# Newton refinement on VectorE of the reciprocal square roots behind the row norms and the per-head norms

A Trainium2 kernel in raw Bass, reviewed for correctness before it was run.

## The reference

~~~python
import math
import jax, jax.numpy as jnp
from jax import lax
import numpy as np
D_MODEL = 1024
BATCH = 1
SEQ = 256
DEPTH = 2
HEAD_DIM = 64
SB_HEADS = 8
DIFF_HEADS = 4
SB_WIDTH = SB_HEADS * HEAD_DIM
DIFF_QK_WIDTH = DIFF_HEADS * 2 * HEAD_DIM
DIFF_VDIM = 2 * HEAD_DIM
DIFF_WIDTH = DIFF_HEADS * DIFF_VDIM
MIX_WIDTH = SB_WIDTH + DIFF_WIDTH
QKV_WIDTH = 3 * SB_WIDTH + 2 * DIFF_QK_WIDTH + DIFF_WIDTH
SPLITS = [SB_WIDTH, 2 * SB_WIDTH, 3 * SB_WIDTH,
          3 * SB_WIDTH + DIFF_QK_WIDTH, 3 * SB_WIDTH + 2 * DIFF_QK_WIDTH]
Q_BLOCK = 128
N_BUCKETS = 32
MAX_DISTANCE = 128
D_FF_DENSE = 2816
N_EXPERTS = 8
TOP_K = 2
D_FF_EXPERT = 3584
MOE_BLOCK = 128
N_DENSE = (DEPTH + 1) // 2
N_MOE = DEPTH // 2
NORM_EPS = 1e-6
kernel_name = "hybrid_stickbreak_diffattn_moe"
def rms_norm(x, g):
    xf = x.astype(jnp.float32)
    y = xf * lax.rsqrt(jnp.mean(xf * xf, axis=-1, keepdims=True) + NORM_EPS)
    return (y * g.astype(jnp.float32)).astype(x.dtype)
def t5_causal_bucket(n):
    max_exact = N_BUCKETS // 2
    nf = jnp.maximum(n, 1).astype(jnp.float32)
    large = max_exact + (jnp.log(nf / max_exact) / math.log(MAX_DISTANCE / max_exact)
                         * (N_BUCKETS - max_exact)).astype(jnp.int32)
    large = jnp.minimum(large, N_BUCKETS - 1)
    return jnp.where(n < max_exact, n, large)
def stick_breaking_attention(q, k, v):
    S = q.shape[1]
    scale = HEAD_DIM ** -0.5
    outs = []
    for blk in range(S // Q_BLOCK):
        q0 = blk * Q_BLOCK
        kl = q0 + Q_BLOCK
        z = jnp.einsum('bqhd,bkhd->bhqk', q[:, q0:kl], k[:, :kl]).astype(jnp.float32) * scale
        t_pos = q0 + jnp.arange(Q_BLOCK)[:, None]
        s_pos = jnp.arange(kl)[None, :]
        mask = s_pos < t_pos
        log_stay = jnp.where(mask, jax.nn.log_sigmoid(-z), 0.0)
        between = lax.cumsum(log_stay, axis=3, reverse=True) - log_stay
        a = jnp.where(mask, jnp.exp(jax.nn.log_sigmoid(z) + between), 0.0)
        outs.append(jnp.einsum('bhqk,bkhd->bqhd', a.astype(v.dtype), v[:, :kl]))
    return jnp.concatenate(outs, axis=1)
def differential_attention(q, k, v, bias_by_dist, lam):
    S = q.shape[1]
    scale = HEAD_DIM ** -0.5
    outs = []
    for blk in range(S // Q_BLOCK):
        q0 = blk * Q_BLOCK
        kl = q0 + Q_BLOCK
        z = jnp.einsum('bqhcd,bkhcd->bhcqk', q[:, q0:kl], k[:, :kl]).astype(jnp.float32) * scale
        dist = (q0 + jnp.arange(Q_BLOCK)[:, None]) - jnp.arange(kl)[None, :]
        bias = jnp.take(bias_by_dist, jnp.maximum(dist, 0), axis=0)
        z = z + jnp.transpose(bias, (2, 0, 1))[None, :, None]
        z = jnp.where(dist >= 0, z, -jnp.inf)
        p = jax.nn.softmax(z, axis=-1)
        w = p[:, :, 0] - lam * p[:, :, 1]
        outs.append(jnp.einsum('bhqk,bkhe->bqhe', w.astype(v.dtype), v[:, :kl]))
    return jnp.concatenate(outs, axis=1)
def swiglu(h, w_gate, w_up, w_down):
    return (jax.nn.silu(h @ w_gate) * (h @ w_up)) @ w_down
def moe_swiglu(h, router_w, w_gate, w_up, w_down):
    B, S, D = h.shape
    n = B * S
    xf = h.reshape(n, D)
    logits = jnp.dot(xf.astype(jnp.float32), router_w.astype(jnp.float32))
    top_logit, top_idx = lax.top_k(logits, TOP_K)
    gates = jax.nn.softmax(top_logit, axis=-1)
    n_assign = n * TOP_K
    expert_ids = top_idx.reshape(-1)
    token_ids = jnp.arange(n_assign, dtype=jnp.int32) // TOP_K
    order = jnp.argsort(expert_ids)
    sorted_exp = expert_ids[order]
    sorted_tok = token_ids[order]
    sorted_gate = gates.reshape(-1)[order]
    counts = jnp.bincount(expert_ids, length=N_EXPERTS)
    starts = jnp.cumsum(counts) - counts
    padded = (counts + MOE_BLOCK - 1) // MOE_BLOCK * MOE_BLOCK
    pad_ends = jnp.cumsum(padded)
    pad_starts = pad_ends - padded
    dest = pad_starts[sorted_exp] + (jnp.arange(n_assign, dtype=jnp.int32) - starts[sorted_exp])
    n_blocks = -(-n_assign // MOE_BLOCK) + N_EXPERTS
    cap = n_blocks * MOE_BLOCK
    buf = jnp.zeros((cap, D), xf.dtype).at[dest].set(xf[sorted_tok])
    block_exp = jnp.minimum(
        jnp.searchsorted(pad_ends, jnp.arange(n_blocks, dtype=jnp.int32) * MOE_BLOCK, side='right'),
        N_EXPERTS - 1)
    def expert_block(args):
        xb, e = args
        return swiglu(xb, w_gate[e], w_up[e], w_down[e])
    yb = lax.map(expert_block, (buf.reshape(n_blocks, MOE_BLOCK, D), block_exp))
    y = yb.reshape(cap, D)[dest] * sorted_gate[:, None].astype(xf.dtype)
    out = jax.ops.segment_sum(y, sorted_tok, num_segments=n)
    return out.reshape(B, S, D)
def setup_inputs(seed: int = 0) -> dict:
    key = jax.random.key(seed)
    ks = jax.random.split(key, 24)
    f32 = jnp.float32
    nrm = lambda k, shape, s: jax.random.normal(k, shape, f32) * s
    gain = lambda k, shape: 1.0 + 0.02 * jax.random.normal(k, shape, f32)
    return {
        "x": jax.random.normal(ks[0], (BATCH, SEQ, D_MODEL), f32),
        "w_in": nrm(ks[1], (DEPTH, D_MODEL, QKV_WIDTH), D_MODEL ** -0.5),
        "w_out": nrm(ks[2], (DEPTH, MIX_WIDTH, D_MODEL), MIX_WIDTH ** -0.5),
        "attn_norm": gain(ks[3], (DEPTH, D_MODEL)),
        "ffn_norm": gain(ks[4], (DEPTH, D_MODEL)),
        "sb_out_norm": gain(ks[5], (DEPTH, HEAD_DIM)),
        "diff_subln": gain(ks[6], (DEPTH, DIFF_VDIM)),
        "lambda_q1": nrm(ks[7], (DEPTH, HEAD_DIM), 0.1),
        "lambda_k1": nrm(ks[8], (DEPTH, HEAD_DIM), 0.1),
        "lambda_q2": nrm(ks[9], (DEPTH, HEAD_DIM), 0.1),
        "lambda_k2": nrm(ks[10], (DEPTH, HEAD_DIM), 0.1),
        "rel_bias": nrm(ks[11], (N_BUCKETS, DIFF_HEADS), 0.5),
        "dense_w_gate": nrm(ks[12], (N_DENSE, D_MODEL, D_FF_DENSE), D_MODEL ** -0.5),
        "dense_w_up": nrm(ks[13], (N_DENSE, D_MODEL, D_FF_DENSE), D_MODEL ** -0.5),
        "dense_w_down": nrm(ks[14], (N_DENSE, D_FF_DENSE, D_MODEL), D_FF_DENSE ** -0.5),
        "router_w": nrm(ks[15], (N_MOE, D_MODEL, N_EXPERTS), D_MODEL ** -0.5),
        "expert_w_gate": nrm(ks[16], (N_MOE, N_EXPERTS, D_MODEL, D_FF_EXPERT), D_MODEL ** -0.5),
        "expert_w_up": nrm(ks[17], (N_MOE, N_EXPERTS, D_MODEL, D_FF_EXPERT), D_MODEL ** -0.5),
        "expert_w_down": nrm(ks[18], (N_MOE, N_EXPERTS, D_FF_EXPERT, D_MODEL), D_FF_EXPERT ** -0.5),
        "final_norm": gain(ks[19], (D_MODEL,)),
    }
def reference(x, w_in, w_out, attn_norm, ffn_norm, sb_out_norm, diff_subln,
              lambda_q1, lambda_k1, lambda_q2, lambda_k2, rel_bias,
              dense_w_gate, dense_w_up, dense_w_down, router_w,
              expert_w_gate, expert_w_up, expert_w_down, final_norm):
    B, S, _ = x.shape
    bias_by_dist = rel_bias.astype(jnp.float32)[t5_causal_bucket(jnp.arange(S, dtype=jnp.int32))]
    for i in range(DEPTH):
        h = rms_norm(x, attn_norm[i])
        proj = jnp.einsum('bsd,de->bse', h, w_in[i])
        sb_q, sb_k, sb_v, df_q, df_k, df_v = jnp.split(proj, SPLITS, axis=-1)
        sb = stick_breaking_attention(sb_q.reshape(B, S, SB_HEADS, HEAD_DIM),
                                      sb_k.reshape(B, S, SB_HEADS, HEAD_DIM),
                                      sb_v.reshape(B, S, SB_HEADS, HEAD_DIM))
        sb = rms_norm(sb, sb_out_norm[i]).reshape(B, S, SB_WIDTH)
        lambda_init = 0.8 - 0.6 * math.exp(-0.3 * i)
        lam = (jnp.exp(jnp.sum(lambda_q1[i].astype(jnp.float32) * lambda_k1[i].astype(jnp.float32)))
               - jnp.exp(jnp.sum(lambda_q2[i].astype(jnp.float32) * lambda_k2[i].astype(jnp.float32)))
               + lambda_init)
        df = differential_attention(df_q.reshape(B, S, DIFF_HEADS, 2, HEAD_DIM),
                                    df_k.reshape(B, S, DIFF_HEADS, 2, HEAD_DIM),
                                    df_v.reshape(B, S, DIFF_HEADS, DIFF_VDIM),
                                    bias_by_dist, lam)
        df = (rms_norm(df, diff_subln[i]) * (1.0 - lambda_init)).reshape(B, S, DIFF_WIDTH)
        x = x + jnp.einsum('bse,ed->bsd', jnp.concatenate([sb, df], axis=-1), w_out[i])
        h2 = rms_norm(x, ffn_norm[i])
        if i % 2 == 0:
            j = i // 2
            x = x + swiglu(h2, dense_w_gate[j], dense_w_up[j], dense_w_down[j])
        else:
            j = i // 2
            x = x + moe_swiglu(h2, router_w[j], expert_w_gate[j], expert_w_up[j], expert_w_down[j])
    return rms_norm(x, final_norm)
_drawn_inputs = setup_inputs
def setup_inputs(seed=0):
    import zlib
    import numpy as np
    out = dict(_drawn_inputs(seed))
    spreads = {}
    factors = {'lambda_q2': 3.016, 'final_norm': 2.843}
    for name, (base, spread) in spreads.items():
        noise = np.random.default_rng([zlib.crc32(name.encode()), seed]).standard_normal(out[name].shape)
        drawn = base * np.exp(spread * noise) if base else spread * noise
        out[name] = __import__('jax').numpy.asarray(drawn.astype(out[name].dtype))
    for name, factor in factors.items():
        out[name] = (out[name] * factor).astype(out[name].dtype)
    return out
~~~

## The kernel before

This version passed the check below.

Parts that the change does not touch are left out, as marked.

~~~python
from contextlib import ExitStack
import math
import numpy as np
import concourse.bass as bass
from concourse import mybir
F32 = mybir.dt.float32
F32R = mybir.dt.float32r
BF16 = mybir.dt.bfloat16
I32 = mybir.dt.int32
ALU = mybir.AluOpType
ACT = mybir.ActivationFunctionType
AX = mybir.AxisListType
P = 128
D = 1024
S = 256
TT = S // P
KT = D // P
DEPTH = 2
SB_HEADS, DF_HEADS, HD = 8, 4, 64
HALF = SB_HEADS * HD
QKV = 6 * HALF
FD = 2816
FE = 3584
NE = 8
EPS = 1e-6
CH = 512
N_BUCKETS, MAX_DISTANCE = 32, 128
MASKED = -1.0e30
PIECE = 2048
RAW = 6
SPL = 3
D_FULL = FD // CH
D_REST = FD - D_FULL * CH
FT = FD // P
E_CH = FE // CH
PROJ = 12
WOUT = 4
DENSE_GU = 4 * D_FULL + 2
DENSE_DN = FD * D // (P * PIECE)
LAYER1 = PROJ + WOUT + DENSE_GU + DENSE_DN
MOE0 = LAYER1 + PROJ + WOUT
PER_BLOCK = 6 * E_CH
MAX_BLOCKS = S * 2 // P + NE - 1
TAB = MAX_BLOCKS + 1
NOT_CHOSEN = 1000.0
PAIRS = SB_HEADS // 2
ZW = 3 * P
STEPS = DF_HEADS * TT
SIGN = -2 ** 31
C_ID, C_NTRI, C_NONE, C_TRIS, C_ONE, C_IOTA = (P * i for i in range(6))
C_REV = 6 * P
C_E = C_REV + NE
C_LE = C_E + NE
C_B = C_LE + NE * NE
C_OH = C_B + TAB
C_MASKED = C_OH + 384
C_FLIP = C_MASKED + DF_HEADS
C_END = C_FLIP + P
CONSTS = C_OH
def constants():
# ... lines 61 to 83 left out
    c[N_BUCKETS, C_MASKED:C_MASKED + DF_HEADS] = MASKED
    return c
def lambda_init(layer):
    return 0.8 - 0.6 * math.exp(-0.3 * layer)
def build(nc, x, w_in, w_out, attn_norm, ffn_norm, sb_out_norm, diff_subln, lambda_q1, lambda_k1,
          lambda_q2, lambda_k2, rel_bias, dense_w_gate, dense_w_up, dense_w_down, router_w,
          expert_w_gate, expert_w_up, expert_w_down, final_norm, consts, out):
    with ExitStack() as ctx:
        def sb(name, shape, dt=F32, stack=ctx):
            return stack.enter_context(nc.sbuf_tensor(name, shape, dt))
        def sem(name):
            return ctx.enter_context(nc.semaphore(name))
        raw = sb("raw", [P, RAW, PIECE])
        w_hi = sb("w_hi", [P, SPL, PIECE], F32R)
        w_lo = sb("w_lo", [P, SPL, PIECE], F32R)
        xs = sb("xs", [P, TT, D])
        aT_hi = sb("aT_hi", [P, KT, S], F32R)
        aT_lo = sb("aT_lo", [P, KT, S], F32R)
        hn = sb("hn", [P, TT, D])
        sq = sb("sq", [P, TT * HALF])
        gain = sb("gain", [P, 2, D])
        g_sb = sb("g_sb", [P, DEPTH, HD])
        g_df = sb("g_df", [P, DEPTH, 2 * HD])
        cst = sb("cst", [P, CONSTS])
        eps = sb("eps", [P, 1])
        row_ss, row_ln, row_rstd = sb("row_ss", [P, TT]), sb("row_ln", [P, TT]), sb("row_rstd", [P, TT])
        head_ss, head_ln, head_rstd = sb("head_ss", [P, 16]), sb("head_ln", [P, 16]), sb("head_rstd", [P, 16])
        nlam = sb("nlam", [P, DEPTH])
        bias = sb("bias", [P, DF_HEADS, S])
        ps = ctx.enter_context(nc.psum_tensor("ps", [P, 8, 512], F32))
        with ExitStack() as phase:
            def sp_(name, shape, dt=F32):
                return sb(name, shape, dt, phase)
            qk_sb = sp_("qk_sb", [P, 8, S])
            qk_df = sp_("qk_df", [P, 8, S])
            v_sb = sp_("v_sb", [P, TT, HALF])
            v_df = sp_("v_df", [P, TT, HALF])
            ab = sp_("ab", [P, 2, 2, ZW])
            spl = sp_("spl", [P, 2, 2, ZW])
            zb = sp_("zb", [P, 4, 2, S])
            bias_up = zb[:, 0:2].rearrange("p a c k -> p (a c) k")
            wT = sp_("wT", [P, 2, S])
            mx = sp_("mx", [P, 3, 2])
            es = sp_("es", [P, 3, 2])
            rr = sp_("rr", [P, TT, DF_HEADS, 2])
            r0s = sp_("r0s", [P, TT, DF_HEADS])
            scl = sp_("scl", [P, TT, DF_HEADS])
            coef = sp_("coef", [P, 3, 1])
            with ExitStack() as early:
                lam_in = sb("lam_in", [P, 4, DEPTH, HD], F32, early)
                lam_pr = sb("lam_pr", [P, 2, DEPTH, HD], F32, early)
                lam_s = sb("lam_s", [P, 2, DEPTH], F32, early)
                lam_e = sb("lam_e", [P, 2, DEPTH], F32, early)
                lam_d = sb("lam_d", [P, DEPTH], F32, early)
                bkt = sb("bkt", [N_BUCKETS + 1, 384 + DF_HEADS], F32, early)
                vrow = sb("vrow", [DF_HEADS, 384], F32, early)
                flip = sb("flip", [P, P], F32, early)
            att = sp_("att", [P, 2, 2, ZW])
            wd = sp_("wd", [P, 2, S])
        with ExitStack() as phase:
            hT_hi = sb("hT_hi", [P, FT, S], F32R, phase)
            hT_lo = sb("hT_lo", [P, FT, S], F32R, phase)
        with ExitStack() as phase:
            def se(name, shape, dt=F32):
                return sb(name, shape, dt, phase)
            rT = se("rT", [P, KT, S])
            rw = se("rw", [P, KT, NE])
# ... lines 151 to 180 left out
            xe_lo = se("xe_lo", [P, KT, P], F32R)
            rows3 = se("rows3", [P, 3, TT, D], BF16)
            onehot = se("onehot", [P, TT, P], BF16)
            hot32 = se("hot32", [P, TT, P])
            onehotT = se("onehotT", [P, TT, P], F32R)
            he_hi = se("he_hi", [P, 4, P], F32R)
            he_lo = se("he_lo", [P, 4, P], F32R)
            ye_hi = se("ye_hi", [P, D], F32R)
            ye_lo = se("ye_lo", [P, D], F32R)
            sil = se("sil", [P, 2, CH])
            hid = se("hid", [P, 2, CH])
        scratch = nc.dram_tensor("bias_scratch", (DF_HEADS, 384), F32, kind="Internal").ap()
        ident = cst[:, C_ID:C_ID + P]
        neg_tri = cst[:, C_NTRI:C_NTRI + P]
        neg_one = cst[:, C_NONE:C_NONE + P]
        iota = cst[:, C_IOTA:C_IOTA + P]
        raw_in = [sem(f"raw_in{i}") for i in range(RAW)]
        hi_ready, lo_ready, piece_used = sem("hi_ready"), sem("lo_ready"), sem("piece_used")
        x_in = [sem("x_in0"), sem("x_in1")]
        cst_in, small_in, lam_ld, bkt_in = (sem(n) for n in ("cst_in", "small_in", "lam_ld", "bkt_in"))
        rw_in = sem("rw_in")
        gain_first, gain_in = sem("gain_first"), [sem("gain_in0"), sem("gain_in1")]
        x_done, tile0_done = [sem("x_done0"), sem("x_done1")], sem("tile0_done")
        eps_done, row_rstd_done = sem("eps_done"), sem("row_rstd_done")
        ss_done, head_sums, head_rstd_done, sb_rows = (sem(n) for n in ("ss_done", "head_sums", "head_rstd_done", "sb_rows"))
        rows_done = [sem("rows_done0"), sem("rows_done1")]
        t_done, t_hi, t_lo = sem("t_done"), sem("t_hi"), sem("t_lo")
        proj_saved, proj_saved2 = sem("proj_saved"), sem("proj_saved2")
        z_done, absz_done, ln_done, sp_done, spm_done, tri_done, a_done, am_done, pv_done = (
            sem(n) for n in ("z_done", "absz_done", "ln_done", "sp_done", "spm_done", "tri_done", "a_done", "am_done", "pv_done"))
        z0_done, zd0_done, v_df_saved = sem("z0_done"), sem("zd0_done"), sem("v_df_saved")
        sbo_saved = sem("sbo_saved")
        zd_done, mx_done, e_done, w_done, wt_done, wt_saved, pvd_done = (
            sem(n) for n in ("zd_done", "mx_done", "e_done", "w_done", "wt_done", "wt_saved", "pvd_done"))
        lam_sum, lam_exp, nlam_done = sem("lam_sum"), sem("lam_exp"), sem("nlam_done")
        vrow_mm, vrow_done, scratch_done, bias_in = sem("vrow_mm"), sem("vrow_done"), sem("scratch_done"), sem("bias_in")
        bias_mm, bias_done = sem("bias_mm"), sem("bias_done")
        silu_done, hid_done, hT_hi_done, hT_lo_done = (
            sem(n) for n in ("silu_done", "hid_done", "hT_hi_done", "hT_lo_done"))
        rT_done, lg_done, gap_done, ge_done, chosen_done, pos_done, tab_done = (
            sem(n) for n in ("rT_done", "lg_done", "gap_done", "ge_done", "chosen_done", "pos_done", "tab_done"))
        part_done, rest_done = sem("part_done"), sem("rest_done")
        ga_done, ga_hi, ga_lo = sem("ga_done"), sem("ga_hi"), sem("ga_lo")
        esilu_done, ehid_done, et_done, eh_hi, eh_lo = (
            sem(n) for n in ("esilu_done", "ehid_done", "et_done", "eh_hi", "eh_lo"))
        y_hi, y_lo = sem("y_hi"), sem("y_lo")
        sc_done, sc_added = [sem("sc_done0"), sem("sc_done1")], [sem("sc_added0"), sem("sc_added1")]
        hot_t, hot_saved, hot_ready = (sem(n) for n in ("hot_t", "hot_saved", "hot_ready"))
        out_rows, out_sent = sem("out_rows"), sem("out_sent")
        dve_chain, act_chain = sem("dve_chain"), sem("act_chain")
        win_v = [w_in[l].rearrange("(k p) n -> p k n", p=P) for l in range(DEPTH)]
        wout_v = [w_out[l].rearrange("(k p) n -> p k n", p=P) for l in range(DEPTH)]
# ... lines 233 to 238 left out
        def halves(view, col):
            return [view[:, 4 * h:4 * h + 4, col:col + CH] for h in range(2)]
        sources = []
        for l in range(DEPTH):
# ... lines 243 to 252 left out
        def expert_pieces():
            order = []
            for c in range(E_CH + 1):
                if c < E_CH:
                    order += [("gate", c, 0), ("gate", c, 1), ("up", c, 0), ("up", c, 1)]
                if c > 0:
                    order += [("down", c - 1, 0), ("down", c - 1, 1)]
            return order
        ORDER = expert_pieces()
        assert len(ORDER) == PER_BLOCK and PER_BLOCK % RAW == 0 and PER_BLOCK % SPL == 0
        AT = {k: i for i, k in enumerate(ORDER)}
        ROUNDS = PER_BLOCK // RAW
        def landed(n, b=None):
            return 16 * (n // RAW + 1) if b is None else b * (16 * ROUNDS) + 16 * (n // RAW + 1)
        def nth(n, b=None):
            return n if b is None else b * PER_BLOCK + n
        def split_hi(act, n, b=None):
            act.wait_ge(raw_in[n % RAW], landed(n, b))
# ... lines 271 to 279 left out
        def _(sp):
            for t in range(TT):
                sp.dma_start(xs[:, t, :], x[0, t * P:t * P + P, :]).then_inc(x_in[t], 16)
            def load(n, src, b=None):
                if n >= RAW:
# ... lines 285 to 289 left out
            def load_block(b, e):
                for i, (kind, c, h) in enumerate(ORDER):
# ... lines 292 to 295 left out
                    load(MOE0 + i, src.rearrange("e p k n -> (e p) k n"), b)
            load_block(0, slice(0, 1))
            sp.wait_ge(tab_done, 1)
            blocks = sp.value_load(nbi[0:1, 0:1], min_val=4, max_val=MAX_BLOCKS)
            with sp.Fori(1, blocks) as b:
                load_block(b, bass.ds(sp.value_load(ebi[0:1, bass.ds(b, 1)], min_val=0, max_val=NE - 1), 1))
            for t in range(TT):
                sp.wait_ge(out_rows, t + 1)
                sp.dma_start(out[0, t * P:t * P + P, :], hn[:, t, :]).then_inc(out_sent, 16)
            sp.wait_ge(out_sent, 16 * TT)
        @block.gpsimd
        def _(pool):
# ... lines 308 to 326 left out
            def causal(tile, parity):
                for h in range(2):
                    v = tile[:, parity, h].rearrange("p (a q) -> p a q", q=P)[:, 0:3:2, :]
                    last = nc.gpsimd.affine_select(out=v, in_=v, compare_op=ALU.is_gt, fill=0.0, base=0,
                                                   pattern=[[0, 2], [1, P]], channel_multiplier=-1)
                return last
            for l in range(DEPTH):
                for g in range(PAIRS):
# ... lines 335 to 344 left out
                for t in range(TT):
                    h = hn[:, t, 0:HALF].rearrange("p (h d) -> p h d", d=HD)
                    nc.gpsimd.tensor_tensor(h, h, g_sb[:, l, :].unsqueeze(1).to_broadcast([P, SB_HEADS, HD]),
                                            ALU.mult).then_inc(sb_rows, 1)
                if l == 0:
                    pool.wait_ge(rows_done[1], 3)
# ... lines 351 to 354 left out
        def _(pe):
            def mm3(o, s_hi, s_lo, m_hi, m_lo, start, stop):
                pe.matmul(o, s_hi, m_hi, start=start, stop=False, skip_group_check=True)
                pe.matmul(o, s_hi, m_lo, start=False, stop=False, skip_group_check=True)
                return pe.matmul(o, s_lo, m_hi, start=False, stop=stop, skip_group_check=True)
            def piece(n, b=None):
                pe.wait_ge(lo_ready, nth(n + 1, b))
# ... lines 362 to 647 left out
            scatter(1, 0)
        @block.scalar
        def _(act):
            act.dma_start(gain[:, 0, :], attn_norm[0].partition_broadcast(P)).then_inc(gain_first, 16)
            act.dma_start(cst[:], consts[:, 0:CONSTS]).then_inc(cst_in, 16)
            steps = [0]
            def link(ins):
                steps[0] += 1
                ins.then_inc(act_chain, 1)
                act.wait_ge(act_chain, steps[0])
            def copy(dst, src, scale=1.0):
                return nc.scalar.activation(dst, src, ACT.Copy, scale=scale)
            def both(banks):
                return banks.rearrange("p a s -> p (a s)")
            def inverse_root(dst, ln, sums, size):
                link(nc.scalar.activation(ln, sums, ACT.Ln, scale=1.0 / size, bias=eps[:, 0:1]))
                return nc.scalar.activation(dst, ln, ACT.Exp, scale=-0.5)
            def row_norms(m):
                for t in range(TT):
                    if m == 0:
                        act.wait_ge(x_in[t], 16)
                    else:
                        act.wait_ge(x_done[t], m)
                    one = slice(t, t + 1)
                    link(nc.scalar.activation(sq[:, :], xs[:, t, :], ACT.Square, accum_out=row_ss[:, one]))
                    inverse_root(row_rstd[:, one], row_ln[:, one], row_ss[:, one], D).then_inc(row_rstd_done, 1)
            def turned(r, banks=range(4)):
                for j in banks:
                    act.wait_ge(t_done, 4 * r + j + 1)
                    dst, done = (rT, rT_done) if r == 5 else (aT_hi, t_hi)
                    copy(both(dst[:, 2 * j:2 * j + 2, :]), ps[:, 4 + j, :]).then_inc(done, 1)
            nc.scalar.preload_act_table_set("natural_log_exp_and_others")
            for l in range(DEPTH):
                n0 = LAYER1 * l
                if l == 0:
                    act.wait_ge(eps_done, 1)
                    row_norms(0)
                    split_hi(act, 0)
                    turned(0)
                    split_hi(act, 1)
                    split_hi(act, 2)
                else:
                    row_norms(2)
                    split_hi(act, n0 + 2)
                    turned(3 * l)
                def stay_logs(g):
                    act.wait_ge(absz_done, PAIRS * l + g + 1)
                    a = ab[:, g % 2].rearrange("p h q -> p (h q)")
                    link(nc.scalar.activation(a, a, ACT.Exp))
# ... lines 697 to 702 left out
                split_hi(act, n0 + 4)
                copy(both(qk_sb[:, 0:4, :]), both(ps[:, 0:2, :]), HD ** -0.5).then_inc(proj_saved, 1)
                split_hi(act, n0 + 5)
                if l == 0:
# ... lines 707 to 717 left out
                split_hi(act, n0 + 10)
                copy(both(qk_df[:, 0:4, :]), both(ps[:, 0:2, :]), HD ** -0.5).then_inc(proj_saved, 1)
                weights(1)
                stay_logs(2)
# ... lines 722 to 728 left out
                def exponentials(s):
                    act.wait_ge(mx_done, STEPS * l + s + 1)
                    for c in range(2):
                        z = zb[:, s % 4, c, 0:P * (s % 2 + 1)]
                        last = nc.scalar.activation(z, z, ACT.Exp, bias=mx[:, s % 3, c:c + 1], accum_out=es[:, s % 3, c:c + 1])
                    last.then_inc(e_done, 1)
                exponentials(0)
                weights(3)
                exponentials(1)
                act.wait_ge(pv_done, PAIRS * (l + 1))
                nc.scalar.activation(sq[:, :], both(ps[:, 6:8, :]), ACT.Square).then_inc(ss_done, 1)
                for i in range(2, STEPS + 3):
                    if i < STEPS:
                        exponentials(i)
                    if i == 2:
                        act.wait_ge(head_sums, 2 * l + 1)
                        inverse_root(head_rstd[:], head_ln[:], head_ss[:], HD).then_inc(head_rstd_done, 1)
                    j = i - 3
                    if j >= 0:
# ... lines 748 to 751 left out
                act.wait_ge(pvd_done, l + 1)
                nc.scalar.activation(sq[:, :], both(ps[:, 6:8, :]), ACT.Square).then_inc(ss_done, 1)
                act.wait_ge(head_sums, 2 * l + 2)
                inverse_root(head_rstd[:, 0:8], head_ln[:, 0:8], head_ss[:, 0:8], 2 * HD).then_inc(head_rstd_done, 1)
                split_hi(act, n0 + 15)
                turned(3 * l + 1, range(2, 4))
# ... lines 758 to 762 left out
                if l == 0:
                    for n in range(D_FULL + 1):
# ... lines 765 to 773 left out
                        act.wait_ge(piece_used, min(g + 4, PROJ + WOUT + DENSE_GU))
                        h = hn[:, n % 2, 0:width]
                        nc.scalar.activation(h, both(ps[:, bank:bank + 2, :])[:, 0:width], ACT.Silu).then_inc(silu_done, 1)
                        if last_chunk:
# ... lines 778 to 782 left out
                    nc.scalar.preload_act_table_set("natural_log_exp_and_others")
            copy(rows3[:, 0], hn[:]).then_inc(part_done, 1)
            act.wait_ge(rest_done, 1)
            copy(rows3[:, 1], hn[:]).then_inc(part_done, 1)
            act.wait_ge(gap_done, 1)
            nc.scalar.activation(ed[:], dm[:], ACT.Exp).then_inc(ge_done, 1)
# ... lines 789 to 821 left out
                        act.wait_ge(et_done, b * E_CH + c)
                        copy(both(he_hi[:]), ps[:, 7, :]).then_inc(eh_hi, 1)
                        if c < E_CH:
                            hi_of("down", c - 1, 0)
                        hi_of("down", c - 1, 1)
            gathered(1)
            expert_block(0, True)
            act.wait_ge(tab_done, 1)
            blocks = act.value_load(nbi[0:1, 0:1], min_val=4, max_val=MAX_BLOCKS)
            with act.Fori(1, blocks) as b:
                expert_block(b, False)
            nc.scalar.preload_act_table_set("natural_log_exp_and_others")
            output_hi(blocks)
            row_norms(4)
        @block.vector
        def _(dve):
            steps = [0]
            def link(ins):
                steps[0] += 1
                ins.then_inc(dve_chain, 1)
                dve.wait_ge(dve_chain, steps[0])
            V = nc.vector
            def both(banks):
                return banks.rearrange("p a s -> p (a s)")
            def normalise(m, t):
                dve.wait_ge(row_rstd_done, TT * m + t + 1)
                if t == 0:
                    dve.wait_ge(gain_first if m == 0 else gain_in[m % 2], 16 if m == 0 else 16 * ((m + 1) // 2))
                V.scalar_tensor_tensor(out=hn[:, t, :], in0=xs[:, t, :], scalar=row_rstd[:, t:t + 1],
                                       in1=gain[:, m % 2, :], op0=ALU.mult, op1=ALU.mult).then_inc(
                                           out_rows if m == 4 else rows_done[t], 1)
            def turned(r, banks=range(4)):
                for j in banks:
                    dve.wait_ge(t_hi, 4 * r + j + 1)
                    V.tensor_tensor(both(aT_lo[:, 2 * j:2 * j + 2, :]), ps[:, 4 + j, :],
                                    both(aT_hi[:, 2 * j:2 * j + 2, :]).bitcast(F32), ALU.subtract).then_inc(t_lo, 1)
            V.memset(eps[:], EPS).then_inc(eps_done, 1)
            for l in range(DEPTH):
                n0 = LAYER1 * l
                if l == 0:
                    for t in range(TT):
                        normalise(0, t)
                    split_lo(dve, 0)
                turned(3 * l)
                split_lo(dve, n0 + 1)
                split_lo(dve, n0 + 2)
                def minus_abs(g):
                    dve.wait_ge(z_done, PAIRS * l + g + 1)
                    dve.wait_ge(z0_done, PAIRS * l + g + 1)
                    bank = (4, 2)[g % 2]
                    V.tensor_scalar(ab[:, g % 2].bitcast(I32), ps[:, bank:bank + 2, 0:ZW].bitcast(I32), SIGN, None,
                                    ALU.bitwise_or).then_inc(absz_done, 1)
                def softplus(g):
                    dve.wait_ge(ln_done, PAIRS * l + g + 1)
                    bank = (4, 2)[g % 2]
                    V.scalar_tensor_tensor(out=spl[:, g % 2], in0=ps[:, bank:bank + 2, 0:ZW], scalar=0.0, in1=ab[:, g % 2],
                                           op0=ALU.max, op1=ALU.add).then_inc(sp_done, 1)
                if l == 0:
                    dve.wait_ge(lam_ld, 16 * 4)
                    link(V.tensor_tensor(lam_pr[:], lam_in[:, 0:2], lam_in[:, 2:4], ALU.mult))
                    V.tensor_reduce(lam_s[:], lam_pr[:], AX.X, ALU.add).then_inc(lam_sum, 1)
                split_lo(dve, n0 + 3)
                split_lo(dve, n0 + 4)
# ... lines 885 to 891 left out
                if l == 0:
                    dve.wait_ge(lam_exp, 1)
                    link(V.tensor_tensor(lam_d[:], lam_e[:, 1, :], lam_e[:, 0, :], ALU.subtract))
                    for i in range(DEPTH):
                        link(V.tensor_scalar(nlam[:, i:i + 1], lam_d[:, i:i + 1], -lambda_init(i), None, ALU.add))
                split_lo(dve, n0 + 6)
                softplus(0)
# ... lines 899 to 914 left out
                def scores(s):
# ... lines 916 to 919 left out
                    link(V.tensor_tensor(z, ps[:, bank:bank + 2, 0:n_k],
                                         bias[:, h, S - n_k:S].unsqueeze(1).to_broadcast([P, 2, n_k]), ALU.add))
                    V.tensor_reduce(mx[:, s % 3, :], z, AX.X, ALU.max, negate=True).then_inc(mx_done, 1)
                def weigh(s):
# ... lines 924 to 926 left out
                    link(V.scalar_tensor_tensor(out=coef[:, s % 3, :], in0=es[:, s % 3, 0:1], scalar=nlam[:, l:l + 1],
                                                in1=rr[:, t, h, 1:2], op0=ALU.mult, op1=ALU.mult))
                    if s >= 2:
                        dve.wait_ge(wt_done, STEPS * l + s - 1)
                    V.scalar_tensor_tensor(out=wd[:, s % 2, 0:n_k], in0=zb[:, s % 4, 1, 0:n_k], scalar=coef[:, s % 3, :],
                                           in1=zb[:, s % 4, 0, 0:n_k], op0=ALU.mult, op1=ALU.add).then_inc(w_done, 1)
                def rows(c0, t, n_heads):
                    return hn[:, t, c0:c0 + HALF].rearrange("p (h d) -> p h d", h=n_heads)
                def over_d(a, n_heads):
                    return a.unsqueeze(2).to_broadcast([P, n_heads, HALF // n_heads])
                scores(0)
                dve.wait_ge(piece_used, n0 + 12)
                V.tensor_copy(both(v_df[:]), both(ps[:, 0:2, :])).then_inc(v_df_saved, 1)
                split_lo(dve, n0 + 14)
                if l == 0:
                    dve.wait_ge(small_in, 16 * 2)
                    for i in range(DEPTH):
                        V.tensor_scalar(g_df[:, i, :], g_df[:, i, :], 1.0 - lambda_init(i), None, ALU.mult)
                scores(1)
                for i in range(2, STEPS + 2):
                    if i < STEPS:
                        scores(i)
                    weigh(i - 2)
                    if i == 2:
                        dve.wait_ge(ss_done, 2 * l + 1)
                        V.tensor_reduce(head_ss[:], sq[:].rearrange("p (a d) -> p a d", d=HD), AX.X, ALU.add).then_inc(head_sums, 1)
                    if i == 3:
                        dve.wait_ge(head_rstd_done, 2 * l + 1)
                        for t in range(TT):
                            last = V.tensor_tensor(rows(0, t, SB_HEADS), ps[:, 6 + t, :].rearrange("p (h d) -> p h d", d=HD),
                                                   over_d(head_rstd[:, 8 * t:8 * t + 8], SB_HEADS), ALU.mult)
                        last.then_inc(sbo_saved, 1)
                turned(3 * l + 1, range(2))
                r0 = rr[:, :, :, 0]
                link(V.tensor_tensor(r0s[:], r0, r0, ALU.mult))
                dve.wait_ge(ss_done, 2 * l + 2)
                link(V.tensor_reduce(head_ss[:, 8:16], sq[:].rearrange("p (a d) -> p a d", d=2 * HD), AX.X, ALU.add))
                V.tensor_tensor(head_ss[:, 0:8], head_ss[:, 8:16], r0s[:].rearrange("p t h -> p (t h)"), ALU.mult).then_inc(head_sums, 1)
                dve.wait_ge(head_rstd_done, 2 * l + 2)
                link(V.tensor_tensor(scl[:], head_rstd[:, 0:8].rearrange("p (t h) -> p t h", t=TT), r0, ALU.mult))
                for t in range(TT):
                    last = V.tensor_tensor(rows(HALF, t, DF_HEADS), ps[:, 6 + t, :].rearrange("p (h d) -> p h d", h=DF_HEADS),
                                           over_d(scl[:, t, :], DF_HEADS), ALU.mult)
                link(last)
                for t in range(TT):
                    V.tensor_tensor(rows(HALF, t, DF_HEADS), rows(HALF, t, DF_HEADS),
                                    g_df[:, l, :].unsqueeze(1).to_broadcast([P, DF_HEADS, 2 * HD]), ALU.mult).then_inc(rows_done[t], 1)
                split_lo(dve, n0 + 15)
                turned(3 * l + 1, range(2, 4))
                dve.wait_ge(piece_used, n0 + PROJ + 3)
                for t in range(TT):
                    xv = xs[:, t, 0:CH]
                    V.tensor_tensor(xv, xv, ps[:, t, :], ALU.add)
                split_lo(dve, n0 + 16)
                for t in range(TT):
                    if t == 0:
                        dve.wait_ge(tile0_done, 2 * l + 1)
                    else:
                        dve.wait_ge(piece_used, n0 + PROJ + WOUT)
                    xv = xs[:, t, CH:D]
                    V.tensor_tensor(xv, xv, ps[:, 2 + t, :], ALU.add).then_inc(x_done[t], 1)
                    normalise(2 * l + 1, t)
                if l == 0:
                    turned(2)
                    split_lo(dve, 17)
                    split_lo(dve, 18)
                    for n in range(D_FULL + 1):
# ... lines 994 to 1002 left out
                        dve.wait_ge(silu_done, n + 1)
                        h = hn[:, n % 2, 0:width]
                        V.tensor_tensor(h, h, both(ps[:, bank:bank + 2, :])[:, 0:width], ALU.mult).then_inc(hid_done, 1)
                        if last_chunk:
                            split_lo(dve, PROJ + WOUT + DENSE_GU + 2)
# ... lines 1008 to 1013 left out
                    for t in range(TT):
                        if t == 0:
                            dve.wait_ge(tile0_done, 2)
                        else:
                            dve.wait_ge(piece_used, LAYER1)
                        V.tensor_tensor(xs[:, t, :], xs[:, t, :], both(ps[:, 2 * t:2 * t + 2, :]), ALU.add).then_inc(x_done[t], 1)
                        normalise(2, t)
            V.tensor_copy(counts[:].rearrange("p a k -> p (a k)"), cst[:, C_TRIS:C_TRIS + 2 * P])
            split_lo(dve, MOE0 + 1)
            split_lo(dve, MOE0 + 2)
            dve.wait_ge(part_done, 1)
            V.tensor_tensor(hn[:], hn[:], rows3[:, 0], ALU.subtract).then_inc(rest_done, 1)
            def row(a, width=NE):
                return cst[:, a:a + width]
            def over_e(a):
                return a.unsqueeze(2).to_broadcast([P, TT, NE])
            dve.wait_ge(lg_done, 1)
            link(V.tensor_copy(lg[:].rearrange("p t e -> p (t e)"), ps[:, 0, 0:TT * NE]))
            rev = row(C_REV).unsqueeze(1).to_broadcast([P, TT, NE])
            for lgs, m, eq, rk, r, oh in ((lg, m1, eq1, rk1, r1, oh1), (lg2, m2, eq2, rk2, r2, oh2)):
                link(V.tensor_reduce(m[:], lgs[:], AX.X, ALU.max))
                link(V.tensor_tensor(eq[:], lgs[:], over_e(m[:]), ALU.is_equal))
                link(V.tensor_tensor(rk[:], eq[:], rev, ALU.mult))
                link(V.tensor_reduce(r[:], rk[:], AX.X, ALU.max))
                link(V.tensor_tensor(oh[:], rk[:], over_e(r[:]), ALU.is_equal))
                if lgs is lg:
                    link(V.scalar_tensor_tensor(out=lg2[:], in0=oh1[:], scalar=-3.0e38, in1=lg[:], op0=ALU.mult, op1=ALU.add))
            V.tensor_tensor(chosen[:], oh1[:], oh2[:], ALU.add).then_inc(chosen_done, 1)
            V.tensor_tensor(dm[:], m2[:], m1[:], ALU.subtract).then_inc(gap_done, 1)
            dve.wait_ge(part_done, 2)
            V.tensor_tensor(rows3[:, 2], hn[:], rows3[:, 1], ALU.subtract).then_inc(rest_done, 1)
            dve.wait_ge(pos_done, 1)
            link(V.tensor_scalar(posm0[:].rearrange("p t e -> p (t e)"), ps[:, 1, 0:TT * NE], NOT_CHOSEN, None, ALU.add))
            link(V.tensor_tensor(pm1[:], posm0[:], chosen[:], ALU.mult))
            link(V.tensor_scalar(posm[:], pm1[:], -NOT_CHOSEN, None, ALU.add))
            link(V.tensor_copy(cnt[:], ps[:, 1, TT * NE:TT * NE + NE]))
            def one_hot(places):
# ... lines 1051 to 1056 left out
            def gates():
                dve.wait_ge(ge_done, 1)
                link(V.tensor_scalar(dn[:], ed[:], 1.0, None, ALU.add))
                link(V.reciprocal(g1[:], dn[:]))
                link(V.tensor_tensor(g2[:], ed[:], g1[:], ALU.mult))
                link(V.tensor_tensor(gg1[:], oh1[:], over_e(g1[:]), ALU.mult))
                link(V.tensor_tensor(gg[:], oh2[:], over_e(g2[:]), ALU.mult))
                link(V.tensor_tensor(gg[:], gg[:], gg1[:], ALU.add))
                link(V.tensor_scalar(nb1[:], cnt[:], 0.0, None, ALU.is_gt))
                link(V.memset(nb1[:, 0:1], 1.0))
                link(V.tensor_scalar(nb2[:], cnt[:], float(P), None, ALU.is_gt))
                link(V.tensor_tensor(nbe[:], nb1[:], nb2[:], ALU.add))
            def block_list():
                link(V.tensor_tensor(le8[:], cst[:, C_LE:C_LE + NE * NE].rearrange("p (j e) -> p j e", e=NE),
                                     nbe[:].unsqueeze(1).to_broadcast([P, NE, NE]), ALU.mult))
                link(V.tensor_reduce(ends[:], le8[:], AX.X, ALU.add))
                ends_b = ends[:].unsqueeze(1).to_broadcast([P, TAB, NE])
                link(V.tensor_tensor(cmpb[:], ends_b, row(C_B, TAB).unsqueeze(2).to_broadcast([P, TAB, NE]), ALU.is_le))
                link(V.tensor_reduce(eb[:], cmpb[:], AX.X, ALU.add))
                link(V.tensor_tensor(stb[:], cmpb[:], ends_b, ALU.mult))
                link(V.tensor_reduce(start[:], stb[:], AX.X, ALU.max))
                link(V.tensor_tensor(local[:], row(C_B, TAB), start[:], ALU.subtract))
# ... lines 1079 to 1082 left out
            def block_columns():
                for t in range(TT):
                    for i, (table, res) in enumerate(((posm, sel0), (gg, gate))):
                        link(V.tensor_tensor(tmpb[:, i, t], cm[:], table[:, t, :].unsqueeze(1).to_broadcast([P, TAB, NE]), ALU.mult))
                        link(V.tensor_reduce(res[:, t, :], tmpb[:, i, t], AX.X, ALU.add))
                    link(V.scalar_tensor_tensor(out=sel[:, t, :], in0=local[:], scalar=-float(P), in1=sel0[:, t, :],
                                                op0=ALU.mult, op1=ALU.add))
            def gathered(halves_before):
                for j in range(2):
# ... lines 1092 to 1097 left out
            def add_back(b, t, bank=6):
                dve.wait_ge(sc_done[t], b)
                return V.scalar_tensor_tensor(out=xs[:, t, :], in0=both(ps[:, bank:bank + 2, :]),
                                              scalar=gate[:, t, bass.ds(b - 1, 1)], in1=xs[:, t, :], op0=ALU.mult, op1=ALU.add)
            def expert_block(b, first):
                def lo_of(kind, c, half):
                    if not (first and AT[(kind, c, half)] < SPL):
                        split_lo(dve, MOE0 + AT[(kind, c, half)], b)
                for c in range(E_CH + 1):
# ... lines 1107 to 1110 left out
                    if c > 0:
                        dve.wait_ge(esilu_done, b * E_CH + c)
                        V.tensor_tensor(hid[:, (c - 1) % 2, :], sil[:, (c - 1) % 2, :], ps[:, 2 + (c - 1) % 2, :],
                                        ALU.mult).then_inc(ehid_done, 1)
                    elif not first:
                        output_lo(b)
# ... lines 1117 to 1157 left out
_INS = ["x", "w_in", "w_out", "attn_norm", "ffn_norm", "sb_out_norm", "diff_subln", "lambda_q1", "lambda_k1",
        "lambda_q2", "lambda_k2", "rel_bias", "dense_w_gate", "dense_w_up", "dense_w_down", "router_w",
        "expert_w_gate", "expert_w_up", "expert_w_down", "final_norm"]
def kernel(**inputs):
# ... lines 1162 to 1166 left out
    args = [nc.dram_tensor(n, a.shape, mybir.dt.from_np(a.dtype), kind="ExternalInput").ap() for n, a in arrays.items()]
    out = nc.dram_tensor("out_x", (1, S, D), F32, kind="ExternalOutput").ap()
# ... lines 1169 to 1172 left out
~~~

## The change

ScalarE builds every reciprocal root as `Exp(-0.5 * Ln(...))`, whose two table lookups leave it short of fp32 accuracy. The change keeps that value as a first guess. VectorE recomputes the mean square plus epsilon from the same sums and applies one Newton step, y·(1.5 − 0.5·v·y²), before the norm uses it. A new semaphore `row_ss_done` publishes the row sums to both engines, so VectorE can prepare v while ScalarE computes the guess.

~~~diff
--- before.py
+++ after.py
@@ -105,10 +105,12 @@
         g_sb = sb("g_sb", [P, DEPTH, HD])
         g_df = sb("g_df", [P, DEPTH, 2 * HD])
         cst = sb("cst", [P, CONSTS])
         eps = sb("eps", [P, 1])
-        row_ss, row_ln, row_rstd = sb("row_ss", [P, TT]), sb("row_ln", [P, TT]), sb("row_rstd", [P, TT])
-        head_ss, head_ln, head_rstd = sb("head_ss", [P, 16]), sb("head_ln", [P, 16]), sb("head_rstd", [P, 16])
+        row_ss, row_ln, row_rstd, row_fine, row_var, row_tmp = (
+            sb(n, [P, TT]) for n in ("row_ss", "row_ln", "row_rstd", "row_fine", "row_var", "row_tmp"))
+        head_ss, head_ln, head_rstd, head_fine, head_var, head_tmp = (
+            sb(n, [P, 16]) for n in ("head_ss", "head_ln", "head_rstd", "head_fine", "head_var", "head_tmp"))
         nlam = sb("nlam", [P, DEPTH])
         bias = sb("bias", [P, DF_HEADS, S])
         ps = ctx.enter_context(nc.psum_tensor("ps", [P, 8, 512], F32))
         with ExitStack() as phase:
@@ -201,8 +203,9 @@
         rw_in = sem("rw_in")
         gain_first, gain_in = sem("gain_first"), [sem("gain_in0"), sem("gain_in1")]
         x_done, tile0_done = [sem("x_done0"), sem("x_done1")], sem("tile0_done")
         eps_done, row_rstd_done = sem("eps_done"), sem("row_rstd_done")
+        row_ss_done = sem("row_ss_done")
         ss_done, head_sums, head_rstd_done, sb_rows = (sem(n) for n in ("ss_done", "head_sums", "head_rstd_done", "sb_rows"))
         rows_done = [sem("rows_done0"), sem("rows_done1")]
         t_done, t_hi, t_lo = sem("t_done"), sem("t_hi"), sem("t_lo")
         proj_saved, proj_saved2 = sem("proj_saved"), sem("proj_saved2")
@@ -668,9 +671,10 @@
                         act.wait_ge(x_in[t], 16)
                     else:
                         act.wait_ge(x_done[t], m)
                     one = slice(t, t + 1)
-                    link(nc.scalar.activation(sq[:, :], xs[:, t, :], ACT.Square, accum_out=row_ss[:, one]))
+                    nc.scalar.activation(sq[:, :], xs[:, t, :], ACT.Square, accum_out=row_ss[:, one]).then_inc(row_ss_done, 1)
+                    act.wait_ge(row_ss_done, TT * m + t + 1)
                     inverse_root(row_rstd[:, one], row_ln[:, one], row_ss[:, one], D).then_inc(row_rstd_done, 1)
             def turned(r, banks=range(4)):
                 for j in banks:
                     act.wait_ge(t_done, 4 * r + j + 1)
@@ -842,13 +846,23 @@
                 dve.wait_ge(dve_chain, steps[0])
             V = nc.vector
             def both(banks):
                 return banks.rearrange("p a s -> p (a s)")
+            def mean_square(v, sums, size):
+                return V.tensor_scalar(v, sums, 1.0 / size, EPS, ALU.mult, ALU.add)
+            def refine(fine, y, v, tmp):
+                link(V.scalar_tensor_tensor(out=tmp, in0=y, scalar=-0.5, in1=y, op0=ALU.mult, op1=ALU.mult))
+                link(V.tensor_tensor(fine, tmp, v, ALU.mult))
+                link(V.scalar_tensor_tensor(out=fine, in0=fine, scalar=1.5, in1=y, op0=ALU.add, op1=ALU.mult))
             def normalise(m, t):
+                one = slice(t, t + 1)
+                dve.wait_ge(row_ss_done, TT * m + t + 1)
+                link(mean_square(row_var[:, one], row_ss[:, one], D))
                 dve.wait_ge(row_rstd_done, TT * m + t + 1)
+                refine(row_fine[:, one], row_rstd[:, one], row_var[:, one], row_tmp[:, one])
                 if t == 0:
                     dve.wait_ge(gain_first if m == 0 else gain_in[m % 2], 16 if m == 0 else 16 * ((m + 1) // 2))
-                V.scalar_tensor_tensor(out=hn[:, t, :], in0=xs[:, t, :], scalar=row_rstd[:, t:t + 1],
+                V.scalar_tensor_tensor(out=hn[:, t, :], in0=xs[:, t, :], scalar=row_fine[:, t:t + 1],
                                        in1=gain[:, m % 2, :], op0=ALU.mult, op1=ALU.mult).then_inc(
                                            out_rows if m == 4 else rows_done[t], 1)
             def turned(r, banks=range(4)):
                 for j in banks:
@@ -949,22 +963,28 @@
                     weigh(i - 2)
                     if i == 2:
                         dve.wait_ge(ss_done, 2 * l + 1)
                         V.tensor_reduce(head_ss[:], sq[:].rearrange("p (a d) -> p a d", d=HD), AX.X, ALU.add).then_inc(head_sums, 1)
+                        dve.wait_ge(head_sums, 2 * l + 1)
+                        mean_square(head_var[:], head_ss[:], HD)
                     if i == 3:
                         dve.wait_ge(head_rstd_done, 2 * l + 1)
+                        refine(head_fine[:], head_rstd[:], head_var[:], head_tmp[:])
                         for t in range(TT):
                             last = V.tensor_tensor(rows(0, t, SB_HEADS), ps[:, 6 + t, :].rearrange("p (h d) -> p h d", d=HD),
-                                                   over_d(head_rstd[:, 8 * t:8 * t + 8], SB_HEADS), ALU.mult)
+                                                   over_d(head_fine[:, 8 * t:8 * t + 8], SB_HEADS), ALU.mult)
                         last.then_inc(sbo_saved, 1)
                 turned(3 * l + 1, range(2))
                 r0 = rr[:, :, :, 0]
                 link(V.tensor_tensor(r0s[:], r0, r0, ALU.mult))
                 dve.wait_ge(ss_done, 2 * l + 2)
                 link(V.tensor_reduce(head_ss[:, 8:16], sq[:].rearrange("p (a d) -> p a d", d=2 * HD), AX.X, ALU.add))
                 V.tensor_tensor(head_ss[:, 0:8], head_ss[:, 8:16], r0s[:].rearrange("p t h -> p (t h)"), ALU.mult).then_inc(head_sums, 1)
+                dve.wait_ge(head_sums, 2 * l + 2)
+                link(mean_square(head_var[:, 0:8], head_ss[:, 0:8], 2 * HD))
                 dve.wait_ge(head_rstd_done, 2 * l + 2)
-                link(V.tensor_tensor(scl[:], head_rstd[:, 0:8].rearrange("p (t h) -> p t h", t=TT), r0, ALU.mult))
+                refine(head_fine[:, 0:8], head_rstd[:, 0:8], head_var[:, 0:8], head_tmp[:, 0:8])
+                link(V.tensor_tensor(scl[:], head_fine[:, 0:8].rearrange("p (t h) -> p t h", t=TT), r0, ALU.mult))
                 for t in range(TT):
                     last = V.tensor_tensor(rows(HALF, t, DF_HEADS), ps[:, 6 + t, :].rearrange("p (h d) -> p h d", h=DF_HEADS),
                                            over_d(scl[:, t, :], DF_HEADS), ALU.mult)
                 link(last)
~~~

## The check

The check is the build for the chip, then a run in the instruction-level simulator with its race detector on. The run must end, and the outputs must be finite and agree with the reference within bounds. The ways it can end:

A. it passes
B. a data race: two accesses to the same memory (SBUF, PSUM or DRAM) that nothing orders, a PSUM bank conflict among them
C. a semaphore race: a wait that different increments can meet, or an increment or clear that is not ordered with a wait and can change what the wait sees
D. deadlock or hang: instructions wait on each other for ever, whether the build finds the cycle, the simulator stops, or the run times out
E. NaN or inf turns up in an output or on the way
F. wrong values: finite, but they differ from the reference by more than the check allows
G. a read of memory that was never written or still holds another tile's data, or an access out of bounds
H. the build refuses the kernel: no space, an operand or instruction that the hardware rules do not allow, or a check of the builder such as low-precision accumulation
I. the chip stops the program with an error

## The review, before the run

**`row_ss`, a new cross-engine read.** ScalarE writes it in the Square's `accum_out`, and `.then_inc(row_ss_done, 1)` sits on that same instruction. ScalarE waits for `TT * m + t + 1`, and `normalise` waits for the same number. `normalise` and `row_norms` run for m = 0 to 4 with two tiles each, so the targets are 1 to 10. ScalarE is the only incrementer and waits after every step, so no other increment can meet a wait. The removed `link` takes its `steps` count and its `act_chain` increment away together, so later links still agree.

**Rewriting `row_ss` and `row_rstd`.** For m ≥ 1 ScalarE first waits `x_done[t] >= m`. VectorE raises that after its linked `mean_square` and linked `refine` of round m − 1, so both earlier reads are complete.

**`refine`.** Each of its three instructions is linked. tmp = −0.5·y², fine = tmp·v, fine = (fine + 1.5)·y, which is the correct step. The in-place third instruction has the same pattern on both sides. The consumer of `row_fine` or `head_fine` follows the last link.

**`row_fine` reuse.** The big multiply in `normalise` is not linked. Tile 1 writes a different column, and the next round's write lies behind many completed links.

**The least trusted place.** At `i == 2`, `mean_square(head_var[:], head_ss[:], HD)` has no link, and `head_var` is read at `i == 3`. In between come `scores(3)`, with its link, and `weigh(1)`. The first link of `refine` also waits before the second instruction reads v. Waiting on a later VectorE completion covers an earlier one on that in-order queue. The passing kernel already relies on this: `link(last)` covers both tiles of `rows(HALF, t, DF_HEADS)` although only the second increments.

**`head_ss`.** The reduce increments `head_sums`, and VectorE then waits for 2l+1. The second product increments again and VectorE waits for 2l+2. These are VectorE's own increments, already issued, so neither wait can hang. The next write, to `head_ss[:, 8:16]`, follows several links after `mean_square` read it.

**`head_rstd`.** ScalarE's second write waits for `head_sums` 2l+2, which VectorE raises after the first `refine` has finished. `head_fine[:, 0:8]` is rewritten only after the `r0s` link, so the earlier multiplies are complete.

**Deadlock.** `row_ss_done` rises before `row_rstd_done`, without help from VectorE beyond the existing `eps_done` and `x_done`. In round 0 the `eps` memset precedes `normalise(0, 0)`. No new cycle appears.

**Links after the dynamic expert loop.** `normalise(4, t)` now uses `dve_chain` after that loop. This is sound if no link sits inside the loop body. The visible body of `expert_block` itself uses none, and a link counted once while executed several times would already have weakened the old version's waits.

**Space.** The additions are 3·8 + 3·64 = 216 bytes per partition, slightly more with padding. Permanent tensors come to about 152.9 KB and the attention phase to about 55.5 KB. The expert phase is the tightest: with the elided small tables estimated, its total is near 210.5 KB. The Trainium skill's SBUF page gives about 208 KiB usable, 212,992 bytes, so roughly 2 KB remain. About one hundred semaphores are in use and one is added.

**Operands.** All new operands are fp32 in SBUF and start at partition 0. Immediate scalars in `scalar_tensor_tensor` were already used. The two-operation `tensor_scalar` takes its arguments in the established order.

**Numerics.** v is at least 1e-6 and y at most about 1000, so v·y² stays near 1. Divisors agree with the ScalarE calls: D, HD and 2·HD. The differential branch uses the sums already scaled by r0², as before.

A 94%, B 2%, C 1%, D 0.5%, E 0.3%, F 0.7%, G 0.3%, H 1%, I 0.2%.

Forecast: A

## The result

The version passed the check.

## Which parts matter

Each of these was run through the same check:

- the change without its part at lines 672 to 672 (from `link(nc.scalar.activation(sq[:, :], xs[:, t, :], ACT.Square, accum_out`) of the kernel before: deadlocked ("DeadlockException: Deadlock detected! / simulate(): machine quiescent with 44 timeline(s) still parked — deadlock: /   core 0 I-5146: parked on SemWait { wait: SyncWait { sync_type: semaphore, id: 131, ant_name: Some("t_done"), wait_mode: sem_ge_imm, wait_value: Some(1), wait_reg: None }, receive_overhead_ns: 8 }")

## Why

The change adds one cross-engine handshake and a set of short same-engine chains. Each is ordered by a printed line.

**Row sums.** ScalarE writes `row_ss` and raises `row_ss_done` on that same Square instruction. `normalise` waits with `dve.wait_ge(row_ss_done, TT * m + t + 1)`. With TT = 2 and m from 0 to 4 the targets run from 1 to 10. Each matches one increment, and ScalarE waits for the same number before it goes on to `Ln`.

The run with line 672 put back to `link(...)` decides how much this increment matters: it deadlocked. In that version nothing in the printed code raises `row_ss_done`. The reported waiter is parked on `t_done` at value 1. That fits ScalarE in `turned(0)`, which follows `row_norms(0)` and `split_hi(act, 0)` in its stream: `4 * r + j + 1` is 1 for r = 0 and j = 0.

VectorE's code comes to `normalise(0, 0)` right after the `eps` memset, and there it would wait for `row_ss_done` 1. The multiply that raises `rows_done[0]` comes later in that same call. So ScalarE waits for the transposes, the transposes need the rows, and VectorE holds the rows. The TensorE link in this chain lies in lines left out, and only the first of 44 parked timelines is printed, so the middle is inferred.

**Reuse of the row statistics.** For m ≥ 1 ScalarE waits on `x_done[t]` reaching m before it rewrites `row_ss` and `row_rstd`. VectorE raises that only after `normalise(m - 1, t)`, whose reads of both sit in linked instructions. For m = 4 the raise lies in lines left out. This reuse does not rest on the links alone: `x_done` rises on a later instruction of the same in-order engine, and the version before, which passed, read `row_rstd` in the unlinked multiply.

**The Newton step.** All three instructions of `refine` go through `link`. The VectorE page of the Trainium skill states that the pipeline drain does not make a same-engine read-after-write safe, and names a per-partition scalar read by the next op. `row_fine` is used in exactly that way, so the last link is what protects the big multiply.

**Per-head sums.** After the reduce that raises `head_sums`, VectorE waits for its own increment, 2l+1, before `mean_square` reads `head_ss`. At the second site it waits for 2l+2. The `mean_square` at `i == 2` is not linked itself. Its reader is the second instruction of `refine` at `i == 3`. Before that stand the link in `scores(3)`, the links in `weigh(1)` and the link on `refine`'s first instruction. Each waits for a later instruction of the same in-order engine. The race detector raised nothing here.

**`head_rstd` and `head_fine`.** ScalarE's second write of `head_rstd` waits for `head_sums` 2l+2, raised after the first `refine` has ended. The second `refine` rewrites `head_fine[:, 0:8]` behind several links that follow the stick-breaking multiplies.

**Numbers.** `mean_square` uses D, HD and 2·HD, the sizes given to `inverse_root`, and the same EPS. A relative error e in the guess leaves about 1.5·e² after the step, apart from fp32 rounding. A wrong divisor or a missing epsilon would push the result away from the root (not run).

**What is not settled.** The version before also passed, so nothing shows that this check needs the refinement. No run removes a single link or the self-waits on `head_sums` alone. The build shows that the 216 added bytes per partition fit; the margin is not printed.

## On a chip

How far the chip's `Ln` and `Exp` tables lie from the simulator's values is open, and with it how much the Newton step gains there. The ScalarE page of the Trainium skill gives a measured `exp` error of up to 165 ULP on trn2; nothing shown says whether the simulator models it.

## The review in hindsight

The forecast was right. What decided it was the step on `row_ss`: the increment rides on the Square itself, ScalarE is its only source, and the targets 1 to 10 match on both engines. The run with that line put back deadlocked with a wait on `t_done` 1 parked, which fits a wait on `row_ss_done` that is live in the first round.

The review also picked the one unlinked `mean_square`, `mean_square(head_var[:], head_ss[:], HD)`, and closed it with the links that stand between it and `refine`. It backed this with `link(last)`, a pattern from the version that had already passed.

One argument was loose: that a link inside the expert loop "would already have weakened the old version's waits". That covers waits inside the loop, but the change itself adds links in `normalise(4, t)`, and whether the old VectorE stream had any link after the loop is not visible. The pass supports the conclusion without proving that step.

## What to carry to other kernels

When a result that was private to one engine gains a second reader, move its increment to a shared semaphore, and check that the producer raises it in every round in which the new reader waits, and that the producer's next write waits for that reader; the run without that increment deadlocked. On VectorE, order every read-after-write between two instructions with a semaphore wait or an explicit drain, because the per-op pipeline drain does not do it. Where a VectorE producer is not linked itself, check that a completed wait that covers it (here one on a later VectorE instruction) or an explicit drain stands before its reader, and count out which one that is.
